# A change to a kernel

A Trainium2 kernel in Tile. Each change is traced through the code before it is run; then its result is given, and at the end why.

## The inputs

From the reference program:

~~~python
D_MODEL = 1024
BATCH = 1
SEQ = 256
DEPTH = 2
D_MIX = D_MODEL
GROUP_DIM = 64
W_A = D_MIX // 4
W_SSD = D_MIX // 2
W_CONF = D_MIX - W_A - W_SSD
A_CONV = 3
SSD_HEAD_DIM = 64
SSD_HEADS = W_SSD // SSD_HEAD_DIM
SSD_GROUPS = 2
SSD_STATE = 128
SSD_CONV = 4
SSD_CHUNK = 128
SSD_XBC = W_SSD + 2 * SSD_GROUPS * SSD_STATE
CONF_KERNEL = 31
IN_COLS = 3 * W_A + W_SSD + SSD_XBC + SSD_HEADS + 2 * W_CONF
D_FF = ((8 * D_MODEL // 3 + 127) // 128) * 128
N_EXPERTS = 8
TOP_K = 2
D_FF_EXPERT = 7 * D_MODEL // 2
MOE_BLOCK = 128
N_DENSE = (DEPTH + 1) // 2
N_MOE = DEPTH // 2
EPS = 1e-5
_SPLITS = list(np.cumsum([W_A, W_A, W_A, W_SSD, SSD_XBC, SSD_HEADS])[:])
kernel_name = "hybrid_shortconv_ssd_conformer_moe"
_drawn_inputs = setup_inputs
def setup_inputs(seed: int = 0) -> dict:
    key = jax.random.key(seed)
    ks = jax.random.split(key, 32)
    f32 = jnp.float32
    def nrm(k, shape, scale):
        return jax.random.normal(k, shape, f32) * scale
    def gain(k, shape):
        return 1.0 + 0.02 * jax.random.normal(k, shape, f32)
    dt0 = jnp.exp(jax.random.uniform(ks[5], (DEPTH, SSD_HEADS), f32,
                                     math.log(1e-3), math.log(1e-1)))
    dt_bias = dt0 + jnp.log(-jnp.expm1(-dt0))
    a_log = jnp.log(jax.random.uniform(ks[6], (DEPTH, SSD_HEADS), f32, 1.0, 16.0))
    return {
        'x': jax.random.normal(ks[0], (BATCH, SEQ, D_MODEL), f32),
        'norm_mix': gain(ks[1], (DEPTH, D_MODEL)),
        'w_in': nrm(ks[2], (DEPTH, D_MODEL, IN_COLS), D_MODEL ** -0.5),
        'conv_a_w': nrm(ks[3], (DEPTH, A_CONV, W_A), A_CONV ** -0.5),
        'conv_ssd_w': nrm(ks[4], (DEPTH, SSD_CONV, SSD_XBC), SSD_CONV ** -0.5),
        'conv_ssd_b': nrm(ks[7], (DEPTH, SSD_XBC), 0.02),
        'dt_bias': dt_bias,
        'a_log': a_log,
        'd_skip': 1.0 + 0.1 * jax.random.normal(ks[8], (DEPTH, SSD_HEADS), f32),
        'ssd_norm_w': gain(ks[9], (DEPTH, W_SSD)),
        'conv_conf_w': nrm(ks[10], (DEPTH, CONF_KERNEL, W_CONF), CONF_KERNEL ** -0.5),
        'conv_conf_b': nrm(ks[11], (DEPTH, W_CONF), 0.02),
        'conf_ln_g': gain(ks[12], (DEPTH, W_CONF)),
        'conf_ln_b': nrm(ks[13], (DEPTH, W_CONF), 0.02),
        'w_out': nrm(ks[14], (DEPTH, D_MIX, D_MODEL), D_MIX ** -0.5),
        'norm_ffn': gain(ks[15], (DEPTH, D_MODEL)),
        'ffn_w_gate': nrm(ks[16], (N_DENSE, D_MODEL, D_FF), D_MODEL ** -0.5),
        'ffn_w_up': nrm(ks[17], (N_DENSE, D_MODEL, D_FF), D_MODEL ** -0.5),
        'ffn_w_down': nrm(ks[18], (N_DENSE, D_FF, D_MODEL), D_FF ** -0.5),
        'moe_router': nrm(ks[19], (N_MOE, D_MODEL, N_EXPERTS), D_MODEL ** -0.5),
        'moe_w_gate': nrm(ks[20], (N_MOE, N_EXPERTS, D_MODEL, D_FF_EXPERT), D_MODEL ** -0.5),
        'moe_w_up': nrm(ks[21], (N_MOE, N_EXPERTS, D_MODEL, D_FF_EXPERT), D_MODEL ** -0.5),
        'moe_w_down': nrm(ks[22], (N_MOE, N_EXPERTS, D_FF_EXPERT, D_MODEL), D_FF_EXPERT ** -0.5),
        'norm_final': gain(ks[23], (D_MODEL,)),
    }
def setup_inputs(seed=0):
    import zlib
    import numpy as np
    out = dict(_drawn_inputs(seed))
    spreads = {}
    factors = {'conf_ln_g': 15.69,
     'conf_ln_b': 7.622,
     'norm_final': 24.463,
     'ssd_norm_w': 3.727,
     'norm_ffn': 5.764}
    for name, (base, spread) in spreads.items():
        noise = np.random.default_rng([zlib.crc32(name.encode()), seed]).standard_normal(out[name].shape)
        drawn = base * np.exp(spread * noise) if base else spread * noise
        out[name] = __import__('jax').numpy.asarray(drawn.astype(out[name].dtype))
    for name, factor in factors.items():
        out[name] = (out[name] * factor).astype(out[name].dtype)
    return out
~~~

## The kernel

This version passes the check below. Parts that the changes do not touch are left out, as marked.

~~~python
from contextlib import ExitStack
import concourse.bass as bass
import concourse.tile as tile
from concourse import mybir
from concourse.bass import ds
from concourse._compat import with_exitstack
F32 = mybir.dt.float32
F32R = mybir.dt.float32r
I32 = mybir.dt.int32
AF = mybir.ActivationFunctionType
OP = mybir.AluOpType
AX = mybir.AxisListType
P = 128
T = 256
D = 1024
KD = D // P
DFF = 2816
E = 8
DFE = 3584
EPS = 1e-5
BIG = 1000
RING_A = 4
RING_B = 4
SPLIT = 4
TAP_OFF = -2000
TAPS = 20
MANUAL = {mybir.EngineType.SP}
# ... lines 28 to 34 left out
):
    nc = tc.nc
    ACT, DVE, PE, POOL = nc.scalar, nc.vector, nc.tensor, nc.gpsimd
    const = ctx.enter_context(tc.tile_pool(name="const", bufs=1))
    ring_a = ctx.enter_context(tc.tile_pool(name="ring_a", bufs=RING_A))
    split = ctx.enter_context(tc.tile_pool(name="split", bufs=SPLIT))
    big = ctx.enter_context(tc.tile_pool(name="big", bufs=1))
    psum = ctx.enter_context(tc.tile_pool(name="psum", bufs=1, space=bass.MemoryType.PSUM))
    t1 = ExitStack()
    work = t1.enter_context(tc.tile_pool(name="work", bufs=1))
    ctx.enter_context(tc.manual_schedule(engines=MANUAL))
    NB = {"A": 4, "B": 2, "C": 2}
    def bank(tag):
        return psum.tile([P, 512], F32, tag=tag, name=f"ps{tag}", bufs=NB[tag])
    units = []
    def cols_unit(w, c0, n):
        units.append(dict(src=w[:, c0:c0 + n].rearrange("(k p) n -> p k n", p=P), k=KD, n=n, kind="col"))
    def rows_unit(w, r0, kt, c0=0, n=D, kind="row"):
        units.append(dict(src=w[r0:r0 + kt * P, c0:c0 + n].rearrange("(k p) n -> p k n", p=P),
                          k=kt, n=n, kind=kind))
    WIN = [(2312, 512), (1792, 512), (256, 512), (1280, 512), (0, 256), (768, 512)]
    FCH = [(0, 2)] + [(f, 4) for f in range(2, DFF // P, 4)]
    def mixer_units(i):
        for c0, n in WIN:
            cols_unit(w_in[i], c0, n)
        for h in range(2):
            rows_unit(w_out[i], 512 * h, 4, kind="raw")
    mixer_units(0)
    U_FFN = len(units)
    FU = {}
    def gu_unit(f0):
        units.append(dict(src=[ffn_w_gate[0][:, f0 * P:f0 * P + 256].rearrange("(k p) n -> p k n", p=P),
                               ffn_w_up[0][:, f0 * P:f0 * P + 256].rearrange("(k p) n -> p k n", p=P)],
                          k=KD, n=512, kind="gu"))
    for c, (f0, nf) in enumerate(FCH):
        for f in range(0, nf, 2):
            FU["gu", c, f] = len(units)
            gu_unit(f0 + f)
        if c:
            FU["dn", c - 1] = len(units)
            rows_unit(ffn_w_down[0], FCH[c - 1][0] * P, FCH[c - 1][1])
    FU["dn", len(FCH) - 1] = len(units)
    rows_unit(ffn_w_down[0], FCH[-1][0] * P, FCH[-1][1])
    U_MIX1 = len(units)
    mixer_units(1)
    N_T1 = len(units)
    MU = {}
    KCH = DFE // 512
    for k in range(E * KCH):
        e, c = divmod(k, KCH)
        order = [("g", k), ("u", k), ("d", k - 1)]
        if k == E * KCH - 1:
            order = [("g", k), ("d", k - 1), ("u", k), ("d", k)]
        for nm, kk in order:
            if kk < 0:
                continue
            MU[nm, kk] = len(units)
            e, c = divmod(kk, KCH)
            if nm == "d":
                rows_unit(moe_w_down[0, e], c * 512, 4, kind="mov")
            else:
                rows_unit((moe_w_gate if nm == "g" else moe_w_up)[0, e], 0, KD, c * 512, 512, kind="mov")
    NU = len(units)
    pieces = []
    for u, d in enumerate(units):
        if d["kind"] == "col":
            sl = [(slice(0, d["k"]), slice(j * P, (j + 1) * P)) for j in range(d["n"] // P)]
        elif d["kind"] == "gu":
            sl = [(slice(0, d["k"]), slice((a * 2 + f) * P, (a * 2 + f + 1) * P)) for f in range(2) for a in range(2)]
        elif d["kind"] == "raw":
            sl = []
        elif d["kind"] == "row":
            w = min(D, 1024 // d["k"])
            sl = [(slice(0, d["k"]), slice(j * w, (j + 1) * w)) for j in range(d["n"] // w)]
        else:
            w = 1024 // d["n"]
            sl = [(slice(j * w, (j + 1) * w), slice(0, d["n"])) for j in range(d["k"] // w)]
        d["p0"] = len(pieces)
        d["np"] = len(sl)
        pieces += [(u, a, b) for a, b in sl]
    FINE = {0} | set(range(NU - 6, NU))
    class Stream:
        def __init__(self):
            self.loaded = 0
            self.made = 0
            self.limit = RING_A
            self.freed = 0
            self.ring_b = None
            self.b_open = 0
            self.hl = {}
            self.raw = {}
            self.cap = None
        def place(self, u):
            if self.ring_b is None or u < self.b_open:
                return ring_a, "raw_a"
            r = (u - self.b_open) % (RING_A + RING_B)
            return (self.ring_b, "raw_b") if r < RING_B else (ring_a, "raw_a")
        def load_upto(self, n):
            n = min(n, NU)
            while self.loaded < n:
# ... lines 135 to 137 left out
                t = pool.tile([P, d["k"], d["n"]], F32, tag=tag, name="raw")
                if d["kind"] == "gu":
                    for n, s in enumerate(d["src"]):
                        nc.sync.dma_start(t[:, :, n * 256:(n + 1) * 256], s)
                elif u in FINE:
                    for _, a, b in pieces[d["p0"]:d["p0"] + d["np"]]:
                        nc.sync.dma_start(t[:, a, b], d["src"][:, a, b])
                else:
                    nc.sync.dma_start(t, d["src"])
                self.raw[u] = t
                self.loaded += 1
        def open_b(self, pool):
            self.ring_b = pool
            self.b_open = self.loaded
            self.limit = RING_A + RING_B
            self.load_upto(self.freed + self.limit)
        def direct(self, u):
            self.load_upto(u + 1)
            return self.raw[u]
        def done(self, u):
            self.raw.pop(u)
            while self.freed < self.loaded and self.freed not in self.raw:
                self.freed += 1
            self.load_upto(self.freed + self.limit)
        def make_upto(self, n):
            n = min(n, len(pieces) if self.cap is None else self.cap)
            while self.made < n:
                p = self.made
# ... lines 166 to 171 left out
                hi = split.tile(shp, F32R, tag="hi", name="whi")
                lo = split.tile(shp, F32R, tag="lo", name="wlo")
                ACT.copy(hi, raw)
                DVE.tensor_tensor(lo, raw, hi.bitcast(F32), op=OP.subtract)
                self.hl[p] = (hi, lo)
                self.made += 1
                if p + 1 == units[u]["p0"] + units[u]["np"]:
                    self.done(u)
        def get(self, u, j):
            p = units[u]["p0"] + j
            self.make_upto(p + SPLIT)
            assert self.made > p
            self.hl.pop(p - SPLIT, None)
            return self.hl[p]
    ws = Stream()
    ident = const.tile([P, P], F32, name="ident")
    mask3 = work.tile([P, 3, P], F32, name="mask3")
    upper = mask3[:, 0]
    strict = const.tile([P, P], F32, name="strict")
    ones = const.tile([P, P], F32, name="ones")
    before = const.tile([P, E, E], F32, name="before")
    jp = work.tile([P, P], F32, name="jp")
    POOL.iota(jp, pattern=[[1, P]], base=0, channel_multiplier=-1, allow_small_or_imprecise_dtypes=True)
    DVE.tensor_scalar(ident, jp, 0.0, None, op0=OP.is_equal)
    DVE.memset(ones, 1.0)
    for nm in ("rg", "rc"):
        work.tile([P, 4], F32, tag=nm, name=nm)
        work.tile([P, 4], F32, tag=nm + "v", name=nm + "v")
    work.tile([P, 512], F32, tag="rgb", name="rgb")
    work.tile([P, 4], F32, tag="rs_a4", name="rs_a4")
    work.tile([P, 4], I32, tag="rs_i4", name="rs_i4")
    warm = work.tile([P, 1], F32, name="warm")
    ACT.activation(warm, ones[:, 0:1], AF.Exp)
    xT = big.tile([P, KD, T], F32, tag="x0", name="xT")
    x_tok = big.tile([P, 2, D], F32, tag="x1", name="x_tok")
    nmix0 = work.tile([8, P], F32, name="nmix0")
# ... lines 208 to 211 left out
    POOL.iota(before, pattern=[[1, E], [-1, E]], base=0, channel_multiplier=0, allow_small_or_imprecise_dtypes=True)
    prow = [work.tile([P, P], F32, name=f"prow{i}") for i in range(2)]
    prow2 = work.tile([12, P], F32, name="prow2")
    COL = {}
    wdt = work.tile([P, 2, KD, 8], F32, name="wdt")
    wdh = work.tile([P, 2, KD, 8], F32R, name="wdh")
    wdl = work.tile([P, 2, KD, 8], F32R, name="wdl")
    dtb = work.tile([P, 2, 8], F32, name="dtb")
    alg = work.tile([P, 2, 8], F32, name="alg")
    dsk = work.tile([P, 2, 4], F32, name="dsk")
    wr = const.tile([P, KD, E], F32, name="wr")
    def bcast(ap, dims):
        return bass.AP(tensor=ap.tensor, offset=ap.offset, ap=[[0, P]] + dims)
    def prow_load(i):
        r = 0
        for nm, ap, n in (("conf", conv_conf_w[i].rearrange("k c -> (k c)"), 62),
                          ("conv_ssd", conv_ssd_w[i].rearrange("k c -> (k c)"), 32),
                          ("ssd_b", conv_ssd_b[i], 8), ("norm_mix", norm_mix[i], 8), ("norm_ffn", norm_ffn[i], 8),
                          ("conv_a", conv_a_w[i].rearrange("k c -> (k c)"), 6),
                          ("conf_b", conv_conf_b[i], 2), ("ln_g", conf_ln_g[i], 2)):
            (nc.gpsimd if i else nc.sync).dma_start(prow[i][r:r + n], ap.rearrange("(r c) -> r c", c=P))
            COL[nm] = r
            r += n
# ... lines 235 to 246 left out
    pc = [work.tile([P, P], F32, name=f"pc{i}") for i in range(2)]
    pc2 = work.tile([P, 12], F32, name="pc2")
    pcn = work.tile([P, 8], F32, name="pcn")
    def col(i, nm, j):
        if nm == "ln_b":
            return pc2[:, 2 * i + j:2 * i + j + 1]
        if nm == "ssd_norm":
            return pc2[:, 4 + 4 * i + j:5 + 4 * i + j]
        if nm == "norm_mix" and i == 0:
            return pcn[:, j:j + 1]
        return pc[i][:, COL[nm] + j:COL[nm] + j + 1]
    def tp(dst, src, n=P):
        PE.matmul(dst, lhsT=src, rhs=ident[:n, :n], start=True, stop=True, is_transpose=True)
    start = ctx.enter_context(ExitStack())
    start.enter_context(tc.manual_schedule(engines={mybir.EngineType.Activation, mybir.EngineType.DVE, mybir.EngineType.PE}))
    ps = bank("C")
    tp(ps[:, 0:8], nmix0, 8)
    DVE.tensor_copy(pcn, ps[:, 0:8])
    if True:
        for g in range(2):
            for t in range(2):
                ps = bank("A")
                for j in range(4):
                    tp(ps[:, j * P:(j + 1) * P], x_tok[:, t, (4 * g + j) * P:(4 * g + j + 1) * P])
                (DVE.tensor_copy if t else ACT.copy)(
                    xT[:, 4 * g:4 * g + 4, t * P:(t + 1) * P], ps.rearrange("p (j l) -> p j l", j=4))
    def load_cols(i):
        ps = bank("C")
        tp(ps[:, 0:P], prow[i])
        DVE.tensor_copy(pc[i], ps[:, 0:P])
        ACT.copy(wdh[:, i], wdt[:, i])
        DVE.tensor_tensor(wdl[:, i], wdt[:, i], wdh[:, i].bitcast(F32), op=OP.subtract)
    na = work.tile([P, 2, 8], F32, name="nega")
    def load_rest():
        ps = bank("C")
        PE.matmul(ps[:, 0:12], lhsT=prow2, rhs=ident[:12, :12], start=True, stop=True, is_transpose=True)
        DVE.tensor_copy(pc2, ps[:, 0:12])
        load_cols(1)
        DVE.tensor_tensor(wr, wr, pc[1][:, COL["norm_ffn"]:COL["norm_ffn"] + 8, None].to_broadcast([P, KD, E]),
                          op=OP.mult)
    small = [work]
    def sm(n, name, dt=F32):
        return small[0].tile([P, n], dt, tag=name, name=name, bufs=1)
    def rsqrt(y, v):
        n = v.shape[-1]
        yi = sm(n, f"rs_i{n}", I32)
        a = sm(n, f"rs_a{n}")
        DVE.tensor_scalar(yi, v.bitcast(I32), 1, None, op0=OP.arith_shift_right)
        DVE.tensor_scalar(yi, yi, -1, 0x5f3759df, op0=OP.mult, op1=OP.add)
        y0 = yi.bitcast(F32)
        for it in range(3):
            DVE.scalar_tensor_tensor(a, v, -0.5, y0, op0=OP.mult, op1=OP.mult)
            DVE.tensor_tensor(a, a, y0, op=OP.mult)
            DVE.scalar_tensor_tensor(y, a, 1.5, y0, op0=OP.add, op1=OP.mult)
            y0 = y
    def row_bcast(dst, src_cols):
        for t, c in enumerate(src_cols):
            tp(dst[:, t * P:(t + 1) * P], c.to_broadcast([P, P]))
    def mm3(ps, hi, lo, xh, xl, start, stop):
        kw = dict(skip_group_check=True)
        PE.matmul(ps, lhsT=hi, rhs=xh, start=start, stop=False, **kw)
        PE.matmul(ps, lhsT=hi, rhs=xl, start=False, stop=False, **kw)
        PE.matmul(ps, lhsT=lo, rhs=xh, start=False, stop=stop, **kw)
    def rb2(rb):
        return rb[:, None, :].to_broadcast([P, 2, T])
    def scaled_split(i, nm, j, xh, xl):
        w = col(i, nm, j)
        ACT.activation(xh[:, j], xT[:, j], AF.Copy, scale=w)
        DVE.scalar_tensor_tensor(xl[:, j], xT[:, j], w, xh[:, j].bitcast(F32), op0=OP.mult, op1=OP.subtract)
    def squares():
        sq = big.tile([P, KD, T], F32, tag="x1", name="sq")
        ACT.activation(sq, xT, AF.Square)
        for n in (4, 2, 1):
            DVE.tensor_tensor(sq[:, 0:n], sq[:, 0:n], sq[:, n:2 * n], op=OP.add)
        return sq[:, 0]
    def stage_in():
        return (big.tile([P, KD, T], F32R, tag="x2", name="xh"), big.tile([P, KD, T], F32R, tag="x3", name="xl"))
    def tok_sums(ps, src):
        for t in range(2):
            PE.matmul(ps[:, t:t + 1], lhsT=src[:, t * P:(t + 1) * P], rhs=ones[:, 0:1], start=True, stop=True)
    def rstd_from(ps, n, scale, name):
        v = sm(n, name + "v")
        r = sm(n, name)
        DVE.tensor_scalar(v, ps, scale, EPS, op0=OP.mult, op1=OP.add)
        rsqrt(r, v)
        return r
    def rb_from(r, nt=2, name="rb"):
        ps = bank("C")
        row_bcast(ps, [r[:, t:t + 1] for t in range(nt)])
        rb = work.tile([P, 512 if name == "rgb" else T], F32, tag=name, name=name)[:, :nt * P]
        ACT.copy(rb, ps[:, :nt * P])
        return rb
    def proj_pair(u, j0, xh, xl, n=2, tag="B"):
        ps = bank(tag).rearrange("p (a l) -> p a l", a=2)
        for a in range(n):
            hi, lo = ws.get(u, j0 + a)
            for k in range(KD):
                mm3(ps[:, a], hi[:, k], lo[:, k], xh[:, k], xl[:, k],
                    start=(a == 0 and k == 0), stop=(k == KD - 1))
        return ps
    def mixer(i, u0, xh, xl, sqs):
        UG, UBC, UA, UX, UB, UZ, UO1, UO2 = range(u0, u0 + 8)
        ws.cap = units[UO2 + 1]["p0"]
        own = ExitStack()
        mix = own.enter_context(tc.tile_pool(name="mix", bufs=1, side="right", reuse_waits="tile"))
        def wk(shp, nm, bufs=1, dt=F32):
            return mix.tile(shp, dt, tag=nm, name=nm, bufs=bufs)
        def tmp():
            return work.tile([P, 2, T], F32, tag="tmp", name="tmp", bufs=2)
# ... lines 356 to 360 left out
        yf = [wk([P, 4, T], "yf"), big.tile([P, 4, T], F32, tag="x4", name="yf")]
# ... lines 362 to 373 left out
        def conv4(ps, n, c0):
            xp = xps[n % 2]
            DVE.tensor_tensor(xp[:, :, 3:], ps, rb2(rb), op=OP.mult)
            for a in range(2):
                c = c0 + a
                o = act[:, c]
                ACT.activation(o, xp[:, a, 0:T], AF.Identity, scale=col(i, "conv_ssd", c), bias=col(i, "ssd_b", c))
                for k in range(1, 4):
                    DVE.scalar_tensor_tensor(o, xp[:, a, k:k + T], col(i, "conv_ssd", 8 * k + c), o,
                                             op0=OP.mult, op1=OP.add)
                ACT.activation(o, o, AF.Silu)
# ... lines 385 to 391 left out
        DVE.tensor_tensor(val, ps_v, rb2(rb), op=OP.mult)
        gat = tmp()
        DVE.tensor_tensor(gat, ps_g, rb2(rb), op=OP.mult)
# ... lines 395 to 399 left out
        def taps(k0, k1):
            for k in range(k0, k1):
                for c in range(2):
                    w = col(i, "conf", 2 * k + c)
                    src = gp[:, c, k:k + T]
                    if k == 0:
                        DVE.tensor_scalar(conv[:, c], src, w, col(i, "conf_b", c), op0=OP.mult, op1=OP.add)
                    else:
                        DVE.scalar_tensor_tensor(conv[:, c], src, w, conv[:, c], op0=OP.mult, op1=OP.add)
        with tc.high_priority(offset=TAP_OFF):
            taps(0, TAPS)
        psd = bank("C")
        for k in range(KD):
            mm3(psd[0:8, 0:T], wdh[:, i, k], wdl[:, i, k], xh[:, k], xl[:, k], start=(k == 0), stop=(k == KD - 1))
        dT = sm(T, "dT")[0:8]
        ACT.copy(dT, psd[0:8, 0:T])
        psd = bank("C")
        for t in range(2):
            tp(psd[:, t * 8:t * 8 + 8], dT[:, t * P:(t + 1) * P], 8)
        v = sm(16, "dtv")
        for t in range(2):
            DVE.scalar_tensor_tensor(v[:, t * 8:t * 8 + 8], psd[:, t * 8:t * 8 + 8], r[:, t:t + 1], dtb[:, i],
                                     op0=OP.mult, op1=OP.add)
        av = sm(16, "dta")
        DVE.scalar_tensor_tensor(av, v, -1.0, v, op0=OP.mult, op1=OP.max)
        ex = sm(16, "dte")
        ACT.activation(ex, av, AF.Exp, scale=-1.0)
        z = sm(16, "dtz")
        DVE.tensor_scalar(z, ex, 2.0, None, op0=OP.add)
        DVE.reciprocal(z, z)
        DVE.tensor_tensor(z, z, ex, op=OP.mult)
        z2 = sm(16, "dtz2")
        DVE.tensor_tensor(z2, z, z, op=OP.mult)
# ... lines 433 to 436 left out
        DVE.scalar_tensor_tensor(pl, pl, 1.0, z, op0=OP.add, op1=OP.mult)
        DVE.tensor_scalar(v, v, 0.0, None, op0=OP.max)
        dt = sm(16, "dt")
        DVE.scalar_tensor_tensor(dt, pl, 2.0, v, op0=OP.mult, op1=OP.add)
# ... lines 441 to 445 left out
        psc = bank("C")
        PE.matmul(psc[:, 0:16], lhsT=upper, rhs=dta, start=True, stop=True)
        PE.matmul(psc[:, 16:24], lhsT=ones, rhs=dta[:, 0:8], start=True, stop=True)
        cum = sm(16, "cum")
        DVE.tensor_copy(cum, psc[:, 0:16])
# ... lines 451 to 455 left out
        for g in range(2):
            ps = bank("C")
            PE.matmul(ps[:, 0:256], lhsT=act[:, 4 + g, 0:P], rhs=act[:, 6 + g, :], start=True, stop=True)
            PE.matmul(ps[:, 256:384], lhsT=act[:, 4 + g, P:T], rhs=act[:, 6 + g, P:T], start=True, stop=True)
            m = wk([P, 3, P], "cbm", 2)
            DVE.tensor_tensor(m, ps[:, 0:384].rearrange("p (a l) -> p a l", a=3), mask3, op=OP.mult)
            cbm.append(m)
        if i == 0:
            load_rest()
        mt = {}
        def decay(h):
# ... lines 467 to 471 left out
            ex = wk([P, 3, P], "ex", 2)
            ACT.activation(ex[:, 0], ps[:, 0:P], AF.Relu, scale=-1.0, bias=cum[:, h:h + 1])
            ACT.activation(ex[:, 1], ps[:, P:T], AF.Relu, scale=-1.0, bias=gx[:, h:h + 1])
            ACT.activation(ex[:, 2], ps[:, P:T], AF.Relu, scale=-1.0, bias=cum[:, 8 + h:9 + h])
            ACT.activation(ex, ex, AF.Exp, scale=-1.0)
            m = wk([P, 3, P], "mt", 8)
            DVE.tensor_tensor(m, ex, cbm[h // 4], op=OP.mult)
            mt[h] = m.rearrange("p a l -> p (a l)")
        def y_pair(c2):
            ps = bank("C").rearrange("p (a l) -> p a l", a=2)
            for a in range(2):
                for h in (4 * c2 + 2 * a, 4 * c2 + 2 * a + 1):
                    q = (h % 2) * 64
                    PE.matmul(ps[q:q + 64, a, :], lhsT=xdt[:, 0, h], rhs=mt[h][:, 0:T],
                              start=True, stop=False, skip_group_check=True)
                    PE.matmul(ps[q:q + 64, a, P:T], lhsT=xdt[:, 1, h], rhs=mt[h][:, T:T + P],
                              start=False, stop=True, skip_group_check=True)
            for a in range(2):
                c = 2 * c2 + a
                DVE.scalar_tensor_tensor(ys[:, c], act[:, c], dsk[:, i, c:c + 1], ps[:, a], op0=OP.mult, op1=OP.add)
        def z_pair(c2):
            ps = proj_pair(UZ, 2 * c2, xh, xl)
            z2 = zs[:, 2 * c2:2 * c2 + 2]
            DVE.tensor_tensor(z2, ps, rb2(rb), op=OP.mult)
            ACT.activation(z2, z2, AF.Silu)
        def gate(c2):
            z2, y2 = zs[:, 2 * c2:2 * c2 + 2], ys[:, 2 * c2:2 * c2 + 2]
            DVE.tensor_tensor(y2, y2, z2, op=OP.mult)
            s2 = wk([P, 2, T], "s2")
            ACT.activation(s2, y2, AF.Square)
            DVE.tensor_tensor(sqy[:, c2], s2[:, 0], s2[:, 1], op=OP.add)
        for h in range(4):
            decay(h)
        rbq = work.tile([P, T], F32, name="rbq", tag="rbq")
        ACT.activation(rbq, rb, AF.Square)
        ac = tmp()
        DVE.tensor_tensor(ac, psa, rb2(rbq), op=OP.mult)
# ... lines 509 to 516 left out
        DVE.tensor_tensor(ya, ya, rb2(rb), op=OP.mult)
# ... lines 518 to 522 left out
        DVE.tensor_tensor(ya, ya, psb, op=OP.mult)
# ... lines 524 to 536 left out
        def wo(u, j, k0, n):
            raw = ws.direct(u)
            b = u - UO1
            for a in range(2):
                w = slice(j * 256 + a * P, j * 256 + (a + 1) * P)
                for k in range(k0, k0 + n):
                    PE.matmul(acc[j][:, a], lhsT=raw[:, k, w], rhs=yf[b][:, k],
                              start=(b + k == 0 and a == 0), stop=(b + k == 4), skip_group_check=True)
        wo(UO1, 0, 0, 2)
        pss = bank("C")
# ... lines 547 to 550 left out
        with tc.manual_schedule(engines={mybir.EngineType.DVE}):
# ... lines 552 to 559 left out
            if i == 0:
                ws.done(UO1)
            ps = bank("C")
            for c in range(2):
                PE.matmul(ps[:, 0:T], lhsT=ones, rhs=conv[:, c], start=(c == 0), stop=(c == 1))
            for c in range(2):
                DVE.scalar_tensor_tensor(conv[:, c], ps[:, 0:T], -1.0 / 256, conv[:, c], op0=OP.mult, op1=OP.add)
            s2 = wk([P, 2, T], "s2")
            ACT.activation(s2, conv, AF.Square)
            DVE.tensor_tensor(s2[:, 0], s2[:, 0], s2[:, 1], op=OP.add)
            ACT.activation(warm, s2[:, 1, 0:1], AF.Silu)
# ... lines 571 to 578 left out
            for c in range(2):
                DVE.scalar_tensor_tensor(conv[:, c], conv[:, c], col(i, "ln_g", c), rcb, op0=OP.mult, op1=OP.mult)
                ACT.activation(yf[1][:, 2 + c], conv[:, c], AF.Silu, bias=col(i, "ln_b", c))
            ws.cap = None
            ws.make_upto(units[UO2 + 1]["p0"] + SPLIT)
        own.close()
        def last(j):
            wo(UO2, j, 2, 2)
            if j == 3:
                ws.done(UO2)
        return acc, last
    def residual(acc, j):
        DVE.tensor_tensor(xT[:, j], xT[:, j], acc[j // 2][:, j % 2], op=OP.add)
    def ffn(xh, xl, sqs):
        ah, al, ps_of = {}, {}, {}
        NC = len(FCH)
        own = ExitStack()
        fpool = own.enter_context(tc.tile_pool(name="fpool", bufs=2, side="right", reuse_waits="tile"))
        def gu(c, f):
            ps = bank("B" if c else "A").rearrange("p (a l) -> p a l", a=2)
            for a in range(2):
                hi, lo = ws.get(FU["gu", c, f - f % 2], 2 * (f % 2) + a)
                for k in range(KD):
                    mm3(ps[:, a], hi[:, k], lo[:, k], xh[:, k], xl[:, k],
                        start=(a == 0 and k == 0), stop=(k == KD - 1))
            return ps
        def act(c, f, ps):
            g = work.tile([P, 2, T], F32, tag="tmp", name="g", bufs=2)
            DVE.tensor_tensor(g, ps, rb2(rb), op=OP.mult)
            ACT.activation(g[:, 0], g[:, 0], AF.Silu)
            DVE.tensor_tensor(g[:, 0], g[:, 0], g[:, 1], op=OP.mult)
            ACT.copy(ah[c][:, f], g[:, 0])
            DVE.tensor_tensor(al[c][:, f], g[:, 0], ah[c][:, f].bitcast(F32), op=OP.subtract)
        def down(c, j):
            nf = FCH[c][1]
            w = 1024 // nf
            if (j * 256) % w == 0:
                ps_of["dn"] = ws.get(FU["dn", c], j * 256 // w)
            hi, lo = ps_of["dn"]
            o = (j * 256) % w
            for a in range(2):
                q = slice(o + a * P, o + (a + 1) * P)
                for f in range(nf):
                    mm3(acc[j][:, a], hi[:, f, q], lo[:, f, q], ah[c][:, f], al[c][:, f],
                        start=(c == 0 and a == 0 and f == 0), stop=(c == NC - 1 and f == nf - 1))
        for c, (f0, nf) in enumerate(FCH):
            ah[c] = fpool.tile([P, 4, T], F32R, tag="ah", name="ah")
            al[c] = fpool.tile([P, 4, T], F32R, tag="al", name="al")
            for f in range(nf):
                ps = gu(c, f)
                if c == 0 and f == 0:
                    ps_of["first"] = ps
                    pss = bank("C")
                    tok_sums(pss, sqs)
                    r = rstd_from(pss[:, 0:2], 2, 1.0 / D, "rstd")
                    continue
                if c == 0 and f == 1:
                    rb = rb_from(r)
                    act(0, 0, ps_of["first"])
                act(c, f, ps)
            if c == 0:
                acc = [bank("A").rearrange("p (a l) -> p a l", a=2) for _ in range(4)]
            else:
                for j in range(4):
                    down(c - 1, j)
        def last(j):
            down(NC - 1, j)
            if j == 3:
                own.close()
        return acc, last
    xh, xl = stage_in()
    for j in range(KD):
        if j == 1:
            ws.make_upto(1)
            prow_load(0)
        scaled_split(0, "norm_mix", j, xh, xl)
# ... lines 655 to 658 left out
    DVE.tensor_scalar(strict, jp, 0.0, None, op0=OP.is_gt)
    DVE.tensor_scalar(before, before, 0.0, None, op0=OP.is_gt)
    sqs = squares()
    def close(acc, fn, i, nm):
        xh, xl = stage_in()
        for j in range(4):
            fn(j)
            for c in (2 * j, 2 * j + 1):
                residual(acc, c)
                scaled_split(i, nm, c, xh, xl)
        return xh, xl, squares()
# ... lines 670 to 673 left out
    moe = ctx.enter_context(tc.tile_pool(name="moe", bufs=2, reuse_waits="tile"))
    small[0] = moe
    rb_pool = ctx.enter_context(tc.tile_pool(name="ring_b", bufs=RING_B, side="right", reuse_waits="tile"))
    wffn = big.tile([P, D], F32, tag="x2", name="wffn")
    nc.gpsimd.dma_start(wffn, bass.AP(tensor=norm_ffn.tensor, offset=norm_ffn.offset + D, ap=[[0, P], [1, D]]))
    ws.open_b(rb_pool)
    ws.done(U_MIX1 + 6)
    xt = big.tile([P, 2, D], F32, tag="x1", name="xt")
    hn = big.tile([P, 2, D], F32, tag="x3", name="hn")
    lps = bank("C")
    tb = {}
    def route(c):
        for t in range(2):
            PE.matmul(lps[:, t * 8:t * 8 + 8], lhsT=xT[:, c, t * P:(t + 1) * P], rhs=wr[:, c],
                      start=(c == 0 and t == 0), stop=(c == KD - 1), skip_group_check=True)
        for t in range(2):
            if c % 4 == 0:
                tb[t] = bank("B")
            tp(tb[t][:, (c % 4) * P:(c % 4 + 1) * P], xT[:, c, t * P:(t + 1) * P])
        if c % 4 == 3:
            q = slice((c - 3) * P, (c + 1) * P)
            for t in range(2):
                ACT.copy(xt[:, t, q], tb[t])
                DVE.tensor_tensor(hn[:, t, q], tb[t], wffn[:, q], op=OP.mult)
    for j in range(4):
# ... lines 699 to 706 left out
    def sm2(name):
        return sm(16, name).rearrange("p (t e) -> p t e", t=2)
    lg = sm2("lg")
    DVE.tensor_copy(lg, lps[:, 0:16].rearrange("p (t e) -> p t e", t=2))
    gt = moe.tile([P, 512], F32, tag="hh", name="gt", bufs=1)[:, 0:128].rearrange("p (t a b) -> p t a b", t=2, a=8)
    eq = moe.tile([P, 512], F32, tag="hl", name="eq", bufs=1)[:, 0:128].rearrange("p (t a b) -> p t a b", t=2, a=8)
    other = lg[:, :, None, :].to_broadcast([P, 2, E, E])
    mine = lg[:, :, :, None].to_broadcast([P, 2, E, E])
    DVE.tensor_tensor(eq, other, mine, op=OP.is_equal)
    DVE.tensor_tensor(gt, other, mine, op=OP.is_gt)
    DVE.tensor_tensor(eq, eq, before[:, None].to_broadcast([P, 2, E, E]), op=OP.mult)
    DVE.tensor_tensor(gt, gt, eq, op=OP.add)
    rk = sm2("rk")
    DVE.tensor_reduce(rk, gt, op=OP.add, axis=AX.X)
    sel = sm2("sel")
    DVE.tensor_scalar(sel, rk, 1.0, None, op0=OP.is_le)
    pps = bank("C")
    PE.matmul(pps[:, 0:16], lhsT=strict, rhs=sel, start=True, stop=False, skip_group_check=True)
    PE.matmul(pps[:, 8:16], lhsT=ones, rhs=sel[:, 0], start=False, stop=True, skip_group_check=True)
    slot = moe.tile([P, 2, E], F32, name="slot", bufs=1)
    DVE.scalar_tensor_tensor(slot, sel, -float(BIG), pps[:, 0:16].rearrange("p (t e) -> p t e", t=2),
                             op0=OP.mult, op1=OP.add)
    io = [moe.tile([P, P], F32, name=f"io{n}", bufs=1) for n in range(2)]
    for n in range(2):
        POOL.iota(io[n], pattern=[[1, P]], base=n * P - BIG, channel_multiplier=0, allow_small_or_imprecise_dtypes=True)
    def onehot(scol, base):
        g = moe.tile([P, 2, P], F32, tag="G", name="G", bufs=1)
        for t in range(2):
            DVE.tensor_scalar(g[:, t], base, scol(t), None, op0=OP.is_equal)
        return g
    gr = moe.tile([P, 2, E, 2], F32, name="gr", bufs=1)
    cnt_i = moe.tile([P, 1], I32, name="cnt_i", bufs=1)
    def gates():
        ss = sm(2, "ss")
        for t in range(2):
            sq = big.tile([P, D], F32, tag="x2", name="sqt")
            ACT.activation(sq, xt[:, t], AF.Square, accum_out=ss[:, t:t + 1])
        r = rstd_from(ss, 2, 1.0 / D, "rstd")
        DVE.tensor_copy(gr[:, :, :, 1], r[:, :, None].to_broadcast([P, 2, E]))
# ... lines 746 to 754 left out
        DVE.tensor_tensor(dv, dv, r, op=OP.mult)
# ... lines 756 to 758 left out
        DVE.tensor_scalar(g1, g2, 1.0, None, op0=OP.add)
        DVE.reciprocal(g1, g1)
        DVE.tensor_tensor(g2, g2, g1, op=OP.mult)
        for n, g in enumerate((g1, g2)):
            DVE.tensor_tensor(m[n], m[n], g[:, :, None].to_broadcast([P, 2, E]), op=OP.mult)
        DVE.tensor_tensor(gr[:, :, :, 0], m[0], m[1], op=OP.add)
        ps = bank("C")
        PE.matmul(ps[:, 0:8], lhsT=ones, rhs=sel[:, 0], start=True, stop=False)
        PE.matmul(ps[:, 0:8], lhsT=ones, rhs=sel[:, 1], start=False, stop=True)
        cnt = sm(1, "cnt")
        DVE.tensor_reduce(cnt, ps[:, 0:8], op=OP.max, axis=AX.X)
        DVE.tensor_copy(cnt_i, cnt)
    def gather(scol, gcol, base):
        g = onehot(scol, base)
        st = {}
        def part(n):
            ps = bank("C").rearrange("p (j l) -> p j l", j=4)
            for j in range(4):
                c = 4 * n + j
                for t in range(2):
                    PE.matmul(ps[:, j], lhsT=hn[:, t, c * P:(c + 1) * P], rhs=g[:, t],
                              start=(j == 0 and t == 0), stop=(t == 1), skip_group_check=True)
            if n == 0:
                xe = big.tile([P, 2, KD, P], F32R, tag="x0", name="xe")
                st["xh"], st["xl"] = xe[:, 0], xe[:, 1]
            xh, xl = st["xh"], st["xl"]
            ACT.copy(xh[:, 4 * n:4 * n + 4], ps)
            DVE.tensor_tensor(xl[:, 4 * n:4 * n + 4], ps, xh[:, 4 * n:4 * n + 4].bitcast(F32), op=OP.subtract)
        def back():
            ps = bank("C")
            for t in range(2):
                tp(ps[:, t * P:(t + 1) * P], g[:, t])
            for t in range(2):
                PE.matmul(ps[:, T:T + 2], lhsT=g[:, t], rhs=gcol(t), start=(t == 0), stop=(t == 1))
            st["s"] = moe.tile([P, T], F32R, tag="S", name="S")
            ACT.copy(st["s"], ps[:, 0:T])
            gs = moe.tile([P, 2], F32, tag="gs", name="gs")
            DVE.tensor_copy(gs, ps[:, T:T + 2])
            st["g"], st["r"] = gs[:, 0:1], gs[:, 1:2]
        return st, part, back
    def mm_gu(st, piece):
        ps = bank("A")
        xh, xl = st["xh"], st["xl"]
        for k in range(KD):
            hi, lo = piece(k // 2)
            PE.matmul(ps, lhsT=xh[:, k], rhs=hi[:, k % 2], start=(k == 0), stop=False)
            PE.matmul(ps, lhsT=xh[:, k], rhs=lo[:, k % 2], start=False, stop=False)
            PE.matmul(ps, lhsT=xl[:, k], rhs=hi[:, k % 2], start=False, stop=(k == KD - 1))
        return ps
    sgpr = big.tile([P, 2, 512], F32, tag="x4", name="sgpr")
    def swi(st, psg, psu):
        sg, pr = sgpr[:, 0], sgpr[:, 1]
        ACT.activation(sg, psg, AF.Silu, scale=st["r"])
        DVE.scalar_tensor_tensor(pr, psu, st["r"], sg, op0=OP.mult, op1=OP.mult)
        return pr
    def turn(pr):
        ps = bank("C")
        for f in range(4):
            tp(ps[:, f * P:(f + 1) * P], pr[:, f * P:(f + 1) * P])
        hh = moe.tile([P, 512], F32R, tag="hh", name="hh", bufs=1)
        hl = moe.tile([P, 512], F32R, tag="hl", name="hl", bufs=1)
        ACT.copy(hh, ps)
        DVE.tensor_tensor(hl, ps, hh.bitcast(F32), op=OP.subtract)
        return hh, hl
    def mm_down(psd, hh, hl, piece, first, last):
        for f in range(4):
            hi, lo = piece(f)
            q = slice(f * P, (f + 1) * P)
            for v in range(2):
                for n, (a, b) in enumerate(((hh, hi), (hh, lo), (hl, hi))):
                    PE.matmul(psd[v], lhsT=a[:, q], rhs=b[:, 0, v * 512:(v + 1) * 512],
                              start=(first and f == 0 and n == 0), stop=(last and f == 3 and n == 2))
    def y_evac(st, psd):
        st["y"] = big.tile([P, 2, D], F32R, tag="x2", name="y")
        y = st["y"]
        for v in range(2):
            q = slice(v * 512, (v + 1) * 512)
            ACT.activation(y[:, 0, q], psd[v], AF.Copy, scale=st["g"])
            DVE.scalar_tensor_tensor(y[:, 1, q], psd[v], st["g"], y[:, 0, q].bitcast(F32),
                                     op0=OP.mult, op1=OP.subtract)
    def scatter(st, t, v):
        ps = bank("C")
        q = slice(v * 512, (v + 1) * 512)
        for i in range(2):
            PE.matmul(ps, lhsT=st["s"][:, t * P:(t + 1) * P], rhs=st["y"][:, i, q], start=(i == 0), stop=(i == 1))
        DVE.tensor_tensor(xt[:, t, q], xt[:, t, q], ps, op=OP.add)
    NCH = DFE // 512
    NK = E * NCH
    def next_gather(e):
        return gather(lambda t: slot[:, t, e:e + 1], lambda t: gr[:, t, e], io[0])
    def flush(pr, last, psd):
        st, lc, lk = last
        hh, hl = turn(pr)
        return lambda: mm_down(psd, hh, hl, lambda f: ws.get(MU["d", lk], f), lc == 0, lc == NCH - 1)
    cur, part, back = next_gather(0)
    part(0)
    part(1)
    psd = last = prev = pr = None
    for k in range(NK):
        e, c = divmod(k, NCH)
        psg = mm_gu(cur, lambda j: ws.get(MU["g", k], j))
        if k == 0:
            gates()
        if c == 0:
            back()
        if last is not None:
            if last[1] == 0:
                psd = [bank("B"), bank("B")]
            down = flush(pr, last, psd)
            if k == NK - 1:
                down()
        psu = mm_gu(cur, lambda j: ws.get(MU["u", k], j))
        nst = cur
        if c == NCH - 1 and e + 1 < E:
            nst, part, back = next_gather(e + 1)
            part(0)
            part(1)
        if last is not None and k < NK - 1:
            down()
        if last is not None and last[1] == NCH - 1:
            y_evac(last[0], psd)
            prev = last[0]
        pr = swi(cur, psg, psu)
        last = (cur, c, k)
        cur = nst
        if c == 1 and prev is not None:
            for t in range(2):
                for v in range(2):
                    scatter(prev, t, v)
            prev = None
    flush(pr, last, psd)()
    wfin = rb_pool.tile([P, D], F32, tag="raw_b", name="wfin")
    nc.sync.dma_start(wfin, bcast(norm_final, [[1, D]]))
    def final_norm(each):
        o = big.tile([P, 2, 2, 512], F32, tag="x0", name="o")
        ssq = sm(4, "ssq").rearrange("p (t v) -> p t v", t=2)
        rr = sm(2, "rr")
        for t in range(2):
            for v in range(2):
                each(t, v)
                ACT.activation(o[:, t, v], xt[:, t, v * 512:(v + 1) * 512], AF.Square, accum_out=ssq[:, t, v:v + 1])
        DVE.tensor_tensor(rr, ssq[:, :, 0], ssq[:, :, 1], op=OP.add)
        r = rstd_from(rr, 2, 1.0 / D, "rstd")
        for t in range(2):
            for v in range(2):
                q = slice(v * 512, (v + 1) * 512)
                DVE.scalar_tensor_tensor(o[:, t, v], xt[:, t, q], r[:, t:t + 1], wfin[:, q], op0=OP.mult, op1=OP.mult)
                nc.sync.dma_start(out[0, t * P:(t + 1) * P, q], o[:, t, v])
    y_evac(last[0], psd)
    final_norm(lambda t, v: scatter(last[0], t, v))
    rv = nc.values_load(cnt_i[0:1, 0:1], min_val=0, max_val=T,
                        skip_runtime_bounds_check_because="a count of 256 tokens")
    with tc.If(rv > P):
        with tc.For_i(0, E, 1) as e:
            sc = moe.tile([P, 2, 1], F32, tag="sc", name="sc", bufs=1)
            gc = moe.tile([P, 2, 2], F32, tag="gc", name="gc", bufs=1)
            for t in range(2):
                DVE.tensor_copy(sc[:, t], slot[:, t, ds(e, 1)])
                DVE.tensor_copy(gc[:, t], gr[:, t, ds(e, 1)].rearrange("p e n -> p (e n)"))
            st, part, back = gather(lambda t: sc[:, t], lambda t: gc[:, t], io[1])
            part(0)
            part(1)
            back()
            def load(src, k, n):
                raw = ring_a.tile([P, k, n], F32, tag="raw_a", name="raw")
                nc.sync.dma_start(raw, src)
                made = {}
                def piece(j):
                    if j not in made:
                        w = 1024 // n
                        hi = split.tile([P, w, n], F32R, tag="hi", name="whi")
                        lo = split.tile([P, w, n], F32R, tag="lo", name="wlo")
                        ACT.copy(hi, raw[:, j * w:(j + 1) * w])
                        DVE.tensor_tensor(lo, raw[:, j * w:(j + 1) * w], hi.bitcast(F32), op=OP.subtract)
                        made[j] = (hi, lo)
                    return made[j]
                return piece
            psd = None
            for c in range(NCH):
                q = slice(c * 512, (c + 1) * 512)
                wg = load(moe_w_gate[0, ds(e, 1), :, q].rearrange("e (k p) n -> p (e k) n", p=P), KD, 512)
                wu = load(moe_w_up[0, ds(e, 1), :, q].rearrange("e (k p) n -> p (e k) n", p=P), KD, 512)
                wd = load(moe_w_down[0, ds(e, 1), q, :].rearrange("e (k p) n -> p (e k) n", p=P), 4, D)
                psg = mm_gu(st, wg)
                psu = mm_gu(st, wu)
                hh, hl = turn(swi(st, psg, psu))
                if c == 0:
                    psd = [bank("B"), bank("B")]
                mm_down(psd, hh, hl, wd, c == 0, c == NCH - 1)
            y_evac(st, psd)
            for t in range(2):
                for v in range(2):
                    scatter(st, t, v)
        final_norm(lambda t, v: None)
_INS = ['x', 'norm_mix', 'w_in', 'conv_a_w', 'conv_ssd_w', 'conv_ssd_b', 'dt_bias', 'a_log', 'd_skip',
        'ssd_norm_w', 'conv_conf_w', 'conv_conf_b', 'conf_ln_g', 'conf_ln_b', 'w_out', 'norm_ffn',
        'ffn_w_gate', 'ffn_w_up', 'ffn_w_down', 'moe_router', 'moe_w_gate', 'moe_w_up', 'moe_w_down',
        'norm_final']
_OUTS = [((1, 256, 1024), 'float32')]
def kernel(**inputs):
# ... lines 959 to 962 left out
    from concourse.bass_utils import run_bass_kernel_spmd as _run
    nc = _bacc.Bacc("TRN2", target_bir_lowering=False, num_devices=1)
    arrays, args = {}, []
    for name in _INS:
        a = _np.ascontiguousarray(inputs[name])
        arrays[f"in_{name}_dram"] = a
        args.append(nc.dram_tensor(f"in_{name}_dram", a.shape, _mybir.dt.from_np(a.dtype), kind="ExternalInput").ap())
    for i, (shape, dtype) in enumerate(_OUTS):
        dt = _mybir.dt.from_np(_np.dtype(dtype))
        args.append(nc.dram_tensor(f"out_{i}_dram", shape, dt, kind="ExternalOutput").ap())
# ... lines 973 to 978 left out
~~~

## The check

Each version is built for the chip and then run in the instruction-level simulator with its race detector on. The run must end, and the outputs must be finite and agree with the reference within bounds. A version can fail by a data race, a semaphore race, a deadlock, NaN or inf, wrong values, a read of memory that it has not written, or a refusal by the build. The simulator fills memory that was never written with NaN and refuses most reads of bytes that still belong to an earlier tile. Tile gives a tile its slot at its first write; tiles of one tag take their slots in the order in which the code first writes them, while other ready work may be reordered; a deadlock over slots is found when the kernel is built.

## Change 1, to the kernel above

~~~diff
--- before.py
+++ after.py
@@ -84,7 +84,7 @@
         e, c = divmod(k, KCH)
         order = [("g", k), ("u", k), ("d", k - 1)]
         if k == E * KCH - 1:
-            order = [("g", k), ("d", k - 1), ("u", k), ("d", k)]
+            order.append(("d", k))
         for nm, kk in order:
             if kk < 0:
                 continue
@@ -820,18 +820,19 @@
         ACT.copy(hh, ps)
         DVE.tensor_tensor(hl, ps, hh.bitcast(F32), op=OP.subtract)
         return hh, hl
-    def mm_down(psd, hh, hl, piece, first, last):
-        for f in range(4):
+    def mm_down(psd, hh, hl, piece, first, last, fs=range(4)):
+        for f in fs:
             hi, lo = piece(f)
             q = slice(f * P, (f + 1) * P)
             for v in range(2):
                 for n, (a, b) in enumerate(((hh, hi), (hh, lo), (hl, hi))):
                     PE.matmul(psd[v], lhsT=a[:, q], rhs=b[:, 0, v * 512:(v + 1) * 512],
                               start=(first and f == 0 and n == 0), stop=(last and f == 3 and n == 2))
-    def y_evac(st, psd):
-        st["y"] = big.tile([P, 2, D], F32R, tag="x2", name="y")
+    def y_evac(st, psd, vs=(0, 1)):
+        if 0 in vs:
+            st["y"] = big.tile([P, 2, D], F32R, tag="x2", name="y")
         y = st["y"]
-        for v in range(2):
+        for v in vs:
             q = slice(v * 512, (v + 1) * 512)
             ACT.activation(y[:, 0, q], psd[v], AF.Copy, scale=st["g"])
             DVE.scalar_tensor_tensor(y[:, 1, q], psd[v], st["g"], y[:, 0, q].bitcast(F32),
@@ -849,7 +850,7 @@
     def flush(pr, last, psd):
         st, lc, lk = last
         hh, hl = turn(pr)
-        return lambda: mm_down(psd, hh, hl, lambda f: ws.get(MU["d", lk], f), lc == 0, lc == NCH - 1)
+        return lambda fs=range(4): mm_down(psd, hh, hl, lambda f: ws.get(MU["d", lk], f), lc == 0, lc == NCH - 1, fs)
     cur, part, back = next_gather(0)
     part(0)
     part(1)
@@ -865,8 +866,6 @@
             if last[1] == 0:
                 psd = [bank("B"), bank("B")]
             down = flush(pr, last, psd)
-            if k == NK - 1:
-                down()
         psu = mm_gu(cur, lambda j: ws.get(MU["u", k], j))
         nst = cur
         if c == NCH - 1 and e + 1 < E:
@@ -886,26 +885,46 @@
                 for v in range(2):
                     scatter(prev, t, v)
             prev = None
-    flush(pr, last, psd)()
+    st = last[0]
+    down(range(3))
+    hh, hl = turn(pr)
+    down(range(3, 4))
+    hl_d = [ws.get(MU["d", NK - 1], f) for f in range(4)]
+    def last_down(v):
+        for f, (hi, lo) in enumerate(hl_d):
+            for n, (a, b) in enumerate(((hh, hi), (hh, lo), (hl, hi))):
+                PE.matmul(psd[v], lhsT=a[:, f * P:(f + 1) * P], rhs=b[:, 0, v * 512:(v + 1) * 512],
+                          start=False, stop=(f == 3 and n == 2))
+        y_evac(st, psd, (v,))
     wfin = rb_pool.tile([P, D], F32, tag="raw_b", name="wfin")
     nc.sync.dma_start(wfin, bcast(norm_final, [[1, D]]))
     def final_norm(each):
         o = big.tile([P, 2, 2, 512], F32, tag="x0", name="o")
         ssq = sm(4, "ssq").rearrange("p (t v) -> p t v", t=2)
         rr = sm(2, "rr")
-        for t in range(2):
-            for v in range(2):
+        for v in range(2):
+            q = slice(v * 512, (v + 1) * 512)
+            for t in range(2):
                 each(t, v)
-                ACT.activation(o[:, t, v], xt[:, t, v * 512:(v + 1) * 512], AF.Square, accum_out=ssq[:, t, v:v + 1])
+                ACT.activation(sgpr[:, t], xt[:, t, q], AF.Square, accum_out=ssq[:, t, v:v + 1])
+            for t in range(2 - 2 * v):
+                DVE.tensor_tensor(o[:, t, v], xt[:, t, q], wfin[:, q], op=OP.mult)
         DVE.tensor_tensor(rr, ssq[:, :, 0], ssq[:, :, 1], op=OP.add)
         r = rstd_from(rr, 2, 1.0 / D, "rstd")
         for t in range(2):
             for v in range(2):
                 q = slice(v * 512, (v + 1) * 512)
-                DVE.scalar_tensor_tensor(o[:, t, v], xt[:, t, q], r[:, t:t + 1], wfin[:, q], op0=OP.mult, op1=OP.mult)
+                if v == 0:
+                    ACT.activation(o[:, t, v], o[:, t, v], AF.Copy, scale=r[:, t:t + 1])
+                else:
+                    DVE.scalar_tensor_tensor(o[:, t, v], xt[:, t, q], r[:, t:t + 1], wfin[:, q],
+                                             op0=OP.mult, op1=OP.mult)
                 nc.sync.dma_start(out[0, t * P:(t + 1) * P, q], o[:, t, v])
-    y_evac(last[0], psd)
-    final_norm(lambda t, v: scatter(last[0], t, v))
+    def last_half(t, v):
+        if t == 0:
+            last_down(v)
+        scatter(st, t, v)
+    final_norm(last_half)
     rv = nc.values_load(cnt_i[0:1, 0:1], min_val=0, max_val=T,
                         skip_runtime_bounds_check_because="a count of 256 tokens")
     with tc.If(rv > P):
~~~

### Trace

1. The diff, in order.
 - Unit list: at k = 55 the order becomes g55, u55, d54, d55.
 - `mm_down`: takes `fs`.
 - `y_evac`: takes `vs`, and allocates `y` (tag x2) only when 0 is in `vs`.
 - `flush`: its lambda forwards `fs`.
 - Main loop: the early `down()` at k = NK-1 goes.
 - Tail: `down(range(3))`, `turn(pr)` (tags hh, hl, bank C), `down(range(3, 4))`, `hl_d` (four split pairs), `last_down(v)` on `psd[v]` (bank B).
 - `final_norm`: v outermost, Square dumped into `sgpr` (x4), `o` (x0) prefilled with xt*wfin for v = 0 and scaled in place on ScalarE.
 - `last_half`: drives the last product from inside `final_norm`.

2. Stream order against consumption. Each g, u or d unit here has 4 pieces (g/u: w = 2, k = 8; d: w = 1, k = 4). At k = 55 the code gets g55 and then u55. `down()` inside the loop is guarded by `k < NK - 1`, so d54 comes after the loop, then d55. This matches g55, u55, d54, d55. NU is unchanged, so `FINE` still covers six units; it only changes how the loads are cut. `units` indices come from `MU`. The order agrees.

3. Is d54 consumed exactly once? At k = 55, `last` is (cur, 5, 54), so `flush` binds lc = 5, lk = 54 and its own `hh, hl`. `down(range(3))` covers f = 0, 1, 2 and `down(range(3, 4))` covers f = 3. With lc = 5 both `first` and `last` are False, so start and stop stay False and `psd` keeps accumulating. `last_down` then adds d55 with start=False and stops at f = 3, n = 2. The group was opened at chunk 0 of expert 7 with f = 0, n = 0 for each v. The three products per f are the same set as in `mm_down`. Each `psd[v]` is a separate B tile, so the evacuation of `psd[0]` while `psd[1]` is still open meets no shared bank; the Trainium skill makes bits and collisions a matter of bank and quadrant.

4. Do four d55 pairs held at once fit in SPLIT = 4 slots? Let d55 start at p0; d54 is p0-4..p0-1. `get` of p0-4 makes everything below p0, so all of d54 is made at f = 0. f = 1 makes p0, into the slot of p0-4; f = 2 makes p0+1; f = 3 makes p0+2. Then `get(d55, 0)` makes p0+3, which needs the slot of p0-1, whose readers are the f = 3 matmuls already traced. Later gets clamp to `len(pieces)`. Four pairs, four slots, and nothing in this tail allocates split again before `last_down(1)`. `hl.pop` drops only dictionary entries p0-4..p0-1. No pair of d55 is recycled.

5. Can `turn(pr)` overwrite the `hh` that `down(range(3, 4))` still reads? Tags hh and hl have bufs=1. The new tile's first write is `ACT.copy(hh, ps)`, traced before the f = 3 matmuls, which read the old tile. The release of the old tile depends on all its accessors, so the copy waits for f = 3; no overwrite follows. Does that make a cycle? The f = 3 matmuls need old hh/hl and piece p0-1, whose copy and subtract were traced at f = 0, before the new copy. On TensorE they stand after the four transposes of `turn`, which need only `pr` and a bank C slot. Neither needs the new hh. Even with ScalarE in program order, the blocked copy stands ahead of the splits of p0+2 and p0+3 and of later ScalarE work, which f = 3 does not read. The subtract into the new hl likewise waits for f = 3. The wait graph is acyclic.

6. Does the weight ring or `wfin` add a cycle? Every d55 piece is made before `wfin` is traced, so `wfin` is first written after every raw load. It takes a raw_b slot whose old readers are split copies; those wait on the d54 matmuls at most. SP keeps order: loads, wfin, outputs. The first reader of wfin is the VectorE multiply in the v = 0 pass. No split or raw tile waits for wfin.

7. `last_half` trips.
 - (v=0, t=0): `last_down(0)`, then `y` is allocated and both its parts are written for columns 0:512, then scatter(0, 0).
 - (v=0, t=1): scatter(1, 0) reads the same columns.
 - (v=1, t=0): `last_down(1)`, y columns 512:1024 written, then scatter(0, 1).
 - (v=1, t=1): scatter(1, 1).
 
 Every y column read was written first. Expert 6's y was last read by the scatters at k = 50 (c = 1), traced long before. `st` is expert 7's dictionary with `s`, `g` and `r` set by `back()` at k = 49. The later rebinding of `st`, `hh`, `hl` and `psd` in the fallback loop comes after these closures have run.

8. `sgpr` as the Square dump. `sgpr[:, 1]` is `pr`, read by the transposes of `turn(pr)`; the dump of t = 1 comes after scatter(1, 0), and the write-after-read on the same tile is tracked. `sgpr[:, t]` is [P, 512], matching `xt[:, t, q]`. Nothing reads the dump. Each `ssq[:, t, v:v+1]` gets one accumulator write, over the updated xt, before the sum. In the fallback, `swi` rewrites sg and pr before reading them.

9. `o`. The v = 0 trip runs `range(2)` and fills o[:, 0, 0] and o[:, 1, 0]; the v = 1 trip runs `range(0)`. Then v = 0 halves become o*r in place on ScalarE, and v = 1 halves get xt*r*wfin directly. Both equal the old product up to rounding. All four blocks are written before their DMA. The x0 slot held expert 7's xe, whose last readers are the u55 matmuls, already traced. A Copy activation with a per-partition scale is a legal ScalarE form by the Trainium skill's description of scale operands. Operands are fp32 in SBUF; both VectorE inputs start at partition 0, so the two-quadrant hang has no ground.

10. The second `final_norm` in the conditional has a no-op `each`; it allocates a new `o`, reads wfin (raw_b, which the fallback's ring_a loads do not touch) and rewrites the output through the same queue with tracked dependencies. A further check on bank C: `turn(pr)` and four scatters rotate over two slots, each evacuated by a traced copy or add. It closes. No new pool or larger tile appears, so space does not grow.

11. Weighing: no fault was found in the counts, accumulation, lifetimes or final scaling. The riskiest new access is the f = 3 read of old `hh` after the next `hh` of a one-buffer tag is traced; the release depending on every accessor protects the bytes, and nothing that the f = 3 matmuls need waits for the new `hh`, so the wait closes no cycle. The left-out parts of `load_upto` and `make_upto` bear only on asserts and raw slicing. The forecast is a pass, with the remaining doubt on that one-buffer overlap.

Verdict before the run: it passes the check (chance of passing: 86 in 100).

### Result

The version passed the check.

## Why change 1 passed

A near version deadlocked:

~~~text
DeadlockException: Deadlock detected!
Tile sqo_13039 (needed by I-13061, InstActivation from kernel.py::910) is waiting for a slot of tag 'x4' of pool 'big' (bufs=1); all of that tag's slots are held by sgpr_4798.
If the tiles on a line above must be live at the same time, raise bufs= for their tag or give some of them another tag.
  line 993, in kernel: with _tile.TileContext(nc) as tc:
~~~

From that version to this one:

~~~diff
--- before.py
+++ after.py
@@ -901,5 +901,4 @@
     def final_norm(each):
         o = big.tile([P, 2, 2, 512], F32, tag="x0", name="o")
-        sq = big.tile([P, 2, 512], F32, tag="x4", name="sqo")
         ssq = sm(4, "ssq").rearrange("p (t v) -> p t v", t=2)
         rr = sm(2, "rr")
@@ -908,5 +907,5 @@
             for t in range(2):
                 each(t, v)
-                ACT.activation(sq[:, t], xt[:, t, q], AF.Square, accum_out=ssq[:, t, v:v + 1])
+                ACT.activation(sgpr[:, t], xt[:, t, q], AF.Square, accum_out=ssq[:, t, v:v + 1])
             for t in range(2 - 2 * v):
                 DVE.tensor_tensor(o[:, t, v], xt[:, t, q], wfin[:, q], op=OP.mult)
~~~

The easiest place to break is the dump of the squares in `final_norm`, since tag x4 of pool `big` has one slot and `sgpr` holds it. The passing version allocates nothing there: `ACT.activation(sgpr[:, t], xt[:, t, q], AF.Square, ...)` writes the live tile, after the transposes of `turn(pr)` have been traced on `sgpr[:, 1]`.

The near version had `sq = big.tile([P, 2, 512], F32, tag="x4", name="sqo")` and wrote `sq[:, t]`. Its message says that `sqo_13039`, needed by an Activation instruction, waits for x4 while `sgpr_4798` holds every slot. `sgpr` is not finished there: the fallback calls `swi(st, psg, psu)`, which writes and reads `sgpr` again inside `tc.If`. A tile is released only after all its accessors, so a first `final_norm` ahead of the `If` would wait for later code. The message does not name that accessor or the call, so this pair is likely. The rule of one slot comes from the message, the later use from the code.

The other overlap, `hh` with bufs=1, holds because the f = 3 matmuls need nothing that waits for `ACT.copy(hh, ps)`.

On a chip. No chip run of this version is shown, and a pass in the simulator leaves that open.

The trace in hindsight. The forecast was right. Step 8 is nearest the decisive place: it shows that the dump overwrites only finished values and notes that `swi` rewrites `sgpr` in the fallback. It does not draw out that this later use rules out a new x4 tile, and step 11 ranks the `hh` overlap first instead.

Step 2 is false in "`FINE` still covers six units": `{0} | set(range(NU - 6, NU))` has seven members, unit 0 and the last six; the conclusion stands, as the last six are the same units in either order. Step 11 is too narrow in "bear only on asserts and raw slicing": the left-out lines of `load_upto` must also bind the `pool` and `tag` that `pool.tile(...)` uses next, though the diff does not touch them.

The counts of steps 3 to 7 hold: lc = 5 and lk = 54, four d55 pairs in four slots, scatters at k = 50. The pass settles the doubt over `hh` and the split slots for the build. The branch beyond 128 tokens per expert is not shown to have run.

To carry over. When a change adds a scratch buffer under a one-slot tag, list every later access of the tile that holds the slot, conditional fallbacks included; if one of them needs something that waits for the new tile's first write, raise `bufs=`, use another tag, or write the scratch into that tile once its values are dead, and check those last reads.
